# A change to a kernel

A Trainium2 kernel in Tile. Each change is traced through the code before it is run; then its result is given, and at the end why.

## The inputs

From the reference program:

~~~python
D_MODEL = 2048
BATCH = 1
SEQ = 256
DEPTH = 1
HEAD_DIM = 128
ATTN_GROUPS = ((128, 1), (512, 4), (2048, 16))
N_GROUPS = 3
ATTN_HEADS_PER_GROUP = 8
ATTN_QKV_WIDTH = N_GROUPS * ATTN_HEADS_PER_GROUP * HEAD_DIM
ATTN_OUT_WIDTH = ATTN_HEADS_PER_GROUP * HEAD_DIM
HGRN_HEADS = 8
HGRN_KEY_DIM = 128
HGRN_VAL_DIM = 128
HGRN_WIDTH = HGRN_HEADS * HGRN_KEY_DIM
HGRN_CHUNK = 64
ROPE_THETA = 10000.0
NORM_EPS = 1e-6
D_FF = -(-8 * D_MODEL // (3 * 256)) * 256
IN_COLS = 3 * ATTN_QKV_WIDTH + 4 * HGRN_WIDTH + 2 * D_MODEL
kernel_name = "hybrid_dilated_attn_hgrn2_gated_block"
_drawn_inputs = setup_inputs
def setup_inputs(seed: int = 0) -> dict:
    key = jax.random.key(seed)
    ks = jax.random.split(key, 16)
    f32 = jnp.float32
    def w(k, shape, fan_in):
        return jax.random.normal(k, shape, f32) * (fan_in ** -0.5)
    def gain(k, shape):
        return 1.0 + 0.02 * jax.random.normal(k, shape, f32)
    return {
        "x": jax.random.normal(ks[0], (BATCH, SEQ, D_MODEL), f32),
        "w_in": w(ks[1], (DEPTH, D_MODEL, IN_COLS), D_MODEL),
        "w_attn_branch": w(ks[2], (DEPTH, ATTN_OUT_WIDTH, D_MODEL), ATTN_OUT_WIDTH),
        "w_hgrn_branch": w(ks[3], (DEPTH, HGRN_HEADS * HGRN_VAL_DIM, D_MODEL), HGRN_HEADS * HGRN_VAL_DIM),
        "w_mix_out": w(ks[4], (DEPTH, D_MODEL, D_MODEL), D_MODEL),
        "hgrn_lower_bounds": 0.1 * jax.random.normal(ks[5], (DEPTH + 1, HGRN_WIDTH), f32),
        "hgrn_norm_gain": gain(ks[6], (DEPTH, HGRN_HEADS * HGRN_VAL_DIM)),
        "norm_mix_pre": gain(ks[7], (DEPTH, D_MODEL)),
        "norm_mix_post": gain(ks[8], (DEPTH, D_MODEL)),
        "w_ffn_gate_up": w(ks[9], (DEPTH, D_MODEL, 2 * D_FF), D_MODEL),
        "w_ffn_down": w(ks[10], (DEPTH, D_FF, D_MODEL), D_FF),
        "norm_ffn_pre": gain(ks[11], (DEPTH, D_MODEL)),
        "norm_ffn_post": gain(ks[12], (DEPTH, D_MODEL)),
    }
def setup_inputs(seed=0):
    import zlib
    import numpy as np
    out = dict(_drawn_inputs(seed))
    spreads = {}
    factors = {'hgrn_lower_bounds': 5.505,
     'hgrn_norm_gain': 3.56,
     'norm_mix_post': 3.467,
     'norm_ffn_pre': 3.494,
     'norm_ffn_post': 5.042}
    for name, (base, spread) in spreads.items():
        noise = np.random.default_rng([zlib.crc32(name.encode()), seed]).standard_normal(out[name].shape)
        drawn = base * np.exp(spread * noise) if base else spread * noise
        out[name] = __import__('jax').numpy.asarray(drawn.astype(out[name].dtype))
    for name, factor in factors.items():
        out[name] = (out[name] * factor).astype(out[name].dtype)
    return out
~~~

## The kernel

This version passes the check below. Parts that the changes do not touch are left out, as marked.

~~~python
from collections import deque
from contextlib import ExitStack
from itertools import product
import numpy as np
import concourse.bacc as bacc
import concourse.bass as bass
import concourse.tile as tile
from concourse import mybir
from concourse._compat import with_exitstack
from concourse.bass_utils import run_bass_kernel_spmd
from concourse.masks import make_identity
F32 = mybir.dt.float32
F32R = mybir.dt.float32r
I32 = mybir.dt.int32
AF = mybir.ActivationFunctionType
OP = mybir.AluOpType
P = 128
S = 256
D = 2048
KD = D // P
FF = 5632
KF = FF // P
HD = 128
HW = 1024
EPS = 1e-6
QSCALE = HD ** -0.5
LEVELS = (1, 2, 4, 8, 16, 32)
COL_Q, COL_K, COL_V = 0, 3072, 6144
COL_QR, COL_FR, COL_IR, COL_GR = 9216, 10240, 11264, 12288
COL_GA, COL_GB = 13312, 15360
H7 = (0, 1, 2)
PLAIN = [(m, 0) for m in range(KD // 2)]
GATE_UP = [(3, 0), (4, 0), (0, 1), (5, 0), (1, 1), (6, 0), (2, 1), (7, 0)]
MIX = [
# ... lines 35 to 38 left out
PLACE = (0, 2, 1, 3)
DOWN = [[(m, m in by7) for m in range(KF // 2)] for by7 in (range(4, 20, 3), range(3, 19, 3))]
N_F, N_RAW, N_SPLIT, AHEAD, WARM, BRIDGE = 15, 3, 3, 2, 8, 6
class Block:
    def __init__(self, kind, w, nk, col, xs, evac, pre=None, mid=None, post=None):
        self.kind, self.w, self.nk, self.col = kind, w, nk, col
        self.xs, self.evac = xs, evac
        self.pre, self.mid, self.post = pre, mid, post
        self.per = 4 if kind == "W" else 2
        self.width = 1024 // self.per
        self.steps = nk // self.per
        self.banks = None
class Wide:
    def __init__(self, w, cols, order, xs, seven, evac, flip, prep=None, pre=None, mid=None,
                 turn=None, halves=False):
        self.w, self.cols, self.order, self.xs, self.seven = w, cols, order, xs, seven
        self.evac, self.flip, self.prep, self.pre, self.mid = evac, flip, prep, pre, mid
        self.turn, self.halves, self.post = turn, halves, None
        self.last7 = max((i for i, (m, s) in enumerate(order) if s), default=None)
        self.bank, self.open, self.rest = {}, set(), None
class Joined:
    def __init__(self, first, second):
        self.parts, self.n = (first, second), first.shape[-1]
    def __getitem__(self, at):
        rows, c = at
        if c.stop <= self.n:
            return self.parts[0][rows, c]
        return self.parts[1][rows, c.start - self.n : c.stop - self.n]
@with_exitstack
def tile_hybrid_block(ctx: ExitStack, tc: tile.TileContext, t, out):
    nc = tc.nc
    PSUM = bass.MemoryType.PSUM
    cpool = ctx.enter_context(tc.tile_pool(name="cpool", bufs=1, reuse_waits="tile"))
    stream = ctx.enter_context(tc.tile_pool(name="stream", bufs=1, reuse_waits="tile"))
    rpool = ctx.enter_context(tc.tile_pool(name="rpool", bufs=1, reuse_waits="tile"))
    hpool = ctx.enter_context(tc.tile_pool(name="hpool", bufs=1, reuse_waits="tile"))
    accp = ctx.enter_context(tc.tile_pool(name="accp", bufs=4, space=PSUM))
    auxp = ctx.enter_context(tc.tile_pool(name="auxp", bufs=4, space=PSUM))
    ctx.enter_context(tc.manual_schedule())
    serial = [0]
    def nm(s):
        serial[0] += 1
        return f"{s}_{serial[0]}"
    def rslot(s):
        return rpool.tile([P, 1024], F32R, tag="r", bufs=16, name=nm(s))
    def hslot(s):
        return hpool.tile([P, 2, 512], F32, tag="h", bufs=4, name=nm(s))
    def aux():
        return auxp.tile([P, 512], F32, tag="aux", name=nm("aux"))
    def acc_bank():
        return accp.tile([P, 512], F32, tag="acc", name=nm("acc"))
    def p3(s, dtype, n, bufs, tag=None):
        return wide_pool[-1].tile([P, n], dtype, tag=tag or s, bufs=bufs, name=nm(s))
    def small(s, n=8, bufs=6):
        return cpool.tile([P, n], F32, tag=f"small{n}", bufs=bufs, name=nm(s))
    def mm(ps, lhsT, rhs, start, stop):
        nc.tensor.matmul(ps, lhsT, rhs, start=start, stop=stop, skip_group_check=True)
    def rsqrt_mean(dst, ss, n, bias=None):
        w = ss.shape[-1]
        v, y, a = (small(s)[:, :w] for s in ("v", "y", "a"))
        bias = bias or (eps[:, 0:1], eps[:, 1:2])
        nc.scalar.activation(y, ss, AF.Ln, scale=1.0 / n, bias=bias[0])
        nc.scalar.activation(y, y, AF.Exp, scale=-0.5)
        nc.vector.tensor_scalar(v, ss, -0.5 / n, bias[1], op0=OP.mult, op1=OP.add)
        if w == 1:
            nc.vector.scalar_tensor_tensor(out=a, in0=y, scalar=v, in1=y, op0=OP.mult, op1=OP.mult)
        else:
            nc.vector.tensor_mul(a, y, y)
            nc.vector.tensor_mul(a, a, v)
        nc.vector.scalar_tensor_tensor(
            out=dst, in0=a, scalar=1.5, in1=y, op0=OP.add, op1=OP.mult
        )
    warm = cpool.tile([P, 512], mybir.dt.bfloat16, name="warm")
    nc.vector.memset(warm, 0.0)
    ones = cpool.tile([P, P], F32, name="ones")
    nc.gpsimd.memset(ones, 1.0)
    ident = cpool.tile([P, P], F32, name="ident")
    make_identity(nc, ident)
    eps = cpool.tile([P, 16], F32, name="eps")
    nc.gpsimd.memset(eps[:, 0:1], EPS)
    nc.gpsimd.memset(eps[:, 1:2], -0.5 * EPS)
    rowg = cpool.tile([48, P], F32, name="rowg")
    nc.scalar.dma_start(rowg[0:16], t["norm_mix_pre"][0].rearrange("(a p) -> a p", p=P))
    nc.gpsimd.dma_start(rowg[16:32], t["norm_ffn_pre"][0].rearrange("(a p) -> a p", p=P))
    nc.gpsimd.dma_start(
        rowg[32:48], t["hgrn_lower_bounds"].rearrange("l (a p) -> (l a) p", p=P)
    )
    nc.scalar.preload_act_table_set("natural_log_exp_and_others")
    colg = cpool.tile([P, 48], F32, name="colg")
    r1c = cpool.tile([P, 2], F32, name="r1c")
    rzc = cpool.tile([P, 2], F32, name="rzc")
    r2c = cpool.tile([P, 2], F32, name="r2c")
    r3c = cpool.tile([P, 2], F32, name="r3c")
    rowb = cpool.tile([P, S], F32, name="rowb")
    dram = ctx.enter_context(
        tc.tile_pool(name="dram", bufs=1, space=bass.MemoryType.DRAM, reuse_waits="tile")
    )
    ph1 = ExitStack()
    kp = ph1.enter_context(tc.tile_pool(name="kp", bufs=1, reuse_waits="tile"))
    amask = kp.tile([P, 2, 512], F32, name="amask")
    lmask = kp.tile([P, len(LEVELS), 64], F32, name="lmask")
    tabs = kp.tile([P, 4, S], F32, name="tabs")
    lb = kp.tile([P, 120], F32, name="lb")[:, :8]
    lb1 = kp.tile([P, 8], F32, name="lb1")
    ph0 = ExitStack()
    wide_pool = [ph0.enter_context(tc.tile_pool(name="p0", bufs=1, reuse_waits="tile"))]
    cs = wide_pool[0].tile([P, 2, S], F32, name="cs")
    gainr = wide_pool[0].tile([P, HW], F32, name="gainr")
    fp = []
    def fslot(s):
        return fp[0].tile([P, 1024], F32, tag="f", bufs=N_F, name=nm(s))
    def ptile(s):
        pool, n = (wide_pool[-1], 2) if wide_pool else (fp[0], 5)
        return pool.tile([P, 512], F32, tag="p", bufs=n, name=nm(s))
    def end_phase0():
        flush(evacs)
        ph0.close()
        wide_pool.pop()
        fp.append(ph1.enter_context(tc.tile_pool(name="fp", bufs=1, reuse_waits="tile")))
        attnT.append(Split("attnT", 8))
        recT.append(Split("recT", 8))
    blocks, chunks, wides, steps = [], [], [], []
    items_pre = {}
    items, slots, loaded = [], [], [0]
    def add(*args, **kw):
        b = Block(*args, **kw)
        blocks.append(b)
        for c in range(b.steps):
            j = len(chunks)
            if c % 2 == 0:
                slots.append(lambda j=j: load_pair(j))
            items.append((chunks, j, len(slots) - 1))
            chunks.append([b, c, None, None, None])
    def add_wide(w, nk, col, xs, ev, post=None):
        for i in range(2):
            add("W", w, nk, col + 256 * i, xs, both_halves(ev, i), post=post if i == 0 else None)
    def both_halves(ev, i):
        def go(banks):
            s = ptile("sum").rearrange("p (h t) -> p h t", h=2)
            for n, ps in enumerate(banks):
                nc.scalar.activation(s[:, n, :], ps[:, S:], AF.Copy)
            for n, ps in enumerate(banks):
                nc.vector.tensor_add(s[:, n, :], ps[:, :S], s[:, n, :])
            yield from ev(i, s)
        return go
    def add_wide_block(*args, **kw):
        b = Wide(*args, **kw)
        wides.append(b)
        for i in range(len(b.order)):
            n = len(steps)
            slots.append(lambda n=n: load_wide(n))
            items.append((steps, n, len(slots) - 1))
            steps.append([b, i, None, None])
    def load_upto(n):
        while loaded[0] <= min(n, len(slots) - 1):
            slots[loaded[0]]()
            loaded[0] += 1
    def raw_slot():
        return stream.tile([P, 2048], F32, tag="raw", bufs=N_RAW, name=nm("raw"))
    def load_pair(j):
        raw = raw_slot()
        for i in range(2):
            b, c = chunks[j + i][:2]
            dst = chunks[j + i][2] = raw[:, i * 1024 : (i + 1) * 1024]
            rows = b.per * P
            src = b.w[c * rows : (c + 1) * rows, b.col : b.col + b.width]
            nc.sync.dma_start(
                dst.rearrange("p (k c) -> p k c", k=b.per),
                src.rearrange("(k p) c -> p k c", p=P),
            )
    def load_wide(n, pieces=None):
# ... lines 210 to 215 left out
        raw = steps[n][2]
        for g, ks in pieces or ((0, (0, 1)), (1, (0, 1))):
            at = g * 1024 + ks[0] * 512
            src = b.w[
                (2 * m + ks[0]) * P : (2 * m + ks[-1] + 1) * P, b.cols[g] : b.cols[g] + 512
            ]
            nc.sync.dma_start(
                raw[:, at : at + 512 * len(ks)].rearrange("p (k c) -> p k c", k=len(ks)),
                src.rearrange("(k p) c -> p k c", p=P),
            )
    pre, pre_in = {}, {}
    def weight_sums(jobs):
        for n in jobs:
            x = fp[0].tile([P, 2048], F32, tag="pre", bufs=1, name=nm("pre"))
# ... lines 230 to 246 left out
            pre[n] = dram.tile([P, 2048], F32, name=nm("presum"))
            nc.scalar.dma_start(pre[n], x)
            yield
    def fetch_sums(i):
        if i < len(items) and items[i][0] is steps:
            n = items[i][1]
            if n in pre:
                pre_in[n] = [rslot("s").bitcast(F32) for _ in range(2)]
                for h in range(2):
                    nc.sync.dma_start(pre_in[n][h], pre[n][:, h * 1024 : (h + 1) * 1024])
    def ahead_of_time():
        if fp and back:
            advance(back)
    def split(i):
        if i < len(items):
            kind, n = items[i][:2]
            (split_wide if kind is steps else split_chunk)(n)
    def prepare(i):
        split(i + AHEAD)
        fetch_sums(i + AHEAD + 2)
        if i + AHEAD < len(items):
            load_upto(items[i + AHEAD][2] + N_RAW)
    def multiply(i):
        kind, n = items[i][:2]
        if kind is chunks:
            multiply_chunk(n)
            return
        b, c = steps[n][:2]
        def between():
            if b.mid:
                b.mid(c)
                prepare(i)
            advance_lanes()
        multiply_wide(n, between=between)
    def wslot():
        return stream.tile([P, 2048], F32R, tag="w", bufs=N_SPLIT, name=nm("w"))
    def split_chunk(j):
        raw, w = chunks[j][2], wslot()
        chunks[j][3:] = wh, wl = w[:, :1024], w[:, 1024:]
        nc.scalar.activation(wh, raw, AF.Copy)
        nc.vector.tensor_sub(wl, raw, wh.bitcast(F32))
    def split_first(n, at):
        b, i, raw = steps[n][:3]
        if steps[n][3] is None:
            steps[n][3] = wslot(), p3("wl", F32R, 2048, 3)
        hi, lo = steps[n][3]
        c = slice(at * 512, (at + 1) * 512)
        nc.scalar.activation(hi[:, c], raw[:, c], AF.Copy)
        nc.vector.tensor_sub(lo[:, c], raw[:, c], hi[:, c].bitcast(F32))
    def multiply_chunk(j, sides=(0, 1)):
# ... lines 297 to 300 left out
        for s in sides:
            if s == 1 and c == 0 and b.mid:
                b.mid()
            for kk in range(b.per):
                k = b.per * c + kk
                first, last = k == 0, k == b.nk - 1
                xh, xl, both = b.xs(k)
                if b.kind == "N":
                    ps = b.banks[s]
                    sh, sl = (x[:, s * P : (s + 1) * P] for x in (xh, xl))
                    mm(ps, sh, wh[:, kk, :], first, False)
                    mm(ps, sh, wl[:, kk, :], False, False)
                    mm(ps, sl, wh[:, kk, :], False, last)
                    continue
                h, l = (w[:, kk, s * P : (s + 1) * P] for w in (wh, wl))
                pair = [(b.banks[s], h, both), (b.banks[s][:, :S], l, xh)]
                for i, (ps, x, y) in enumerate(pair if k % 2 == 0 else pair[::-1]):
                    mm(ps, x, y, first and i == 0, last and i == 1)
    def split_wide(n):
        b, i, raw = steps[n][:3]
# ... lines 321 to 323 left out
        if (b, i) == spare:
            hi = p3("spare", F32R, 2048, 1, "sum")
            lo = Joined(p3("spare", F32R, 1536, 4, "d"), p3("spare", F32R, 512, 4, "d"))
            nc.scalar.activation(hi, raw, AF.Copy)
            for c in (slice(0, 1536), slice(1536, 2048)):
                nc.vector.tensor_sub(lo[:, c], raw[:, c], hi[:, c].bitcast(F32))
# ... lines 330 to 332 left out
        if not by7:
            for c in (slice(0, 1024), slice(1024, 2048)) if b.halves else (slice(0, 2048),):
                nc.scalar.activation(hi[:, c], raw[:, c], AF.Copy)
                next(prep, None)
                nc.vector.tensor_sub(lo[:, c], raw[:, c], hi[:, c].bitcast(F32))
# ... lines 338 to 340 left out
        if by7 == 2:
            for c, x in zip((slice(0, 1024), slice(1024, 2048)), pre_in.pop(n)):
                nc.scalar.activation(hi[:, c], x, AF.Copy)
                nc.vector.tensor_sub(lo[:, c], x, hi[:, c].bitcast(F32))
            dhi, dlo = p3("dh", F32R, 1536, 4, "d"), p3("dl", F32R, 1536, 4, "d")
            nc.scalar.activation(dhi, d, AF.Copy)
            nc.vector.tensor_sub(dlo, d, dhi.bitcast(F32))
            steps[n][3] = hi, lo, dhi, dlo
            return
        s = p3("sum", F32, 2048, 1)
        nc.vector.tensor_sub(
            s[:, :1024].rearrange("p (a c) -> p a c", a=2),
            raw[:, 512:1536].rearrange("p (a c) -> p a c", a=2),
            raw[:, None, :512].to_broadcast([P, 2, 512]),
        )
        nc.scalar.activation(hi[:, :1024], s[:, :1024], AF.Copy)
        nc.vector.tensor_add(s[:, 1024:1536], raw[:, 512:1024], s[:, 512:1024])
        nc.vector.tensor_sub(s[:, 1536:], raw[:, 1536:], s[:, 1024:1536])
        nc.scalar.activation(hi[:, 1024:], s[:, 1024:], AF.Copy)
        next(prep, None)
        dhi, dlo = p3("dh", F32R, 1536, 4, "d"), p3("dl", F32R, 1536, 4, "d")
        nc.scalar.activation(dhi, d, AF.Copy)
        for c in (slice(0, 1024), slice(1024, 2048)):
            nc.vector.tensor_sub(lo[:, c], s[:, c], hi[:, c].bitcast(F32))
# ... lines 365 to 367 left out
    def multiply_wide(n, sides=(0, 1), groups=(0, 1), between=lambda: None):
        b, i = steps[n][:2]
        m, by7 = b.order[i]
        def bank(key, side):
            if key not in b.bank:
                b.bank[key] = acc_bank() if b.flip != (side == 1) else aux()
            return b.bank[key]
        def prod(key, x, w, j, last=False):
            ps = bank(key, 0 if type(key) is tuple else 1)
            wh, wl = (v[:, j * 512 : (j + 1) * 512] for v in w)
            mm(ps, x[0], wh, key not in b.open, False)
            mm(ps, x[0], wl, False, False)
            mm(ps, x[1], wh, False, last)
            b.open.add(key)
        def act_of(s, k):
            return [x[:, s * P : (s + 1) * P] for x in b.xs(2 * m + k)[:2]]
# ... lines 384 to 397 left out
        t, d, sums = w[:2], w[2:], b.seven(m)
        at = PLACE if by7 == 2 else range(4)
        last = i == b.last7
        def by_raw():
            prod((0, 1), act_of(0, 1), d, 2)
            prod((0, 0), sums(3), d, 0)
            prod("p1", act_of(0, 0), d, 1, last)
        def by_sums():
            prod("p6", sums(1), t, at[2], last)
            prod("p5", sums(0), t, at[1], last)
            prod("p7", sums(2), t, at[0], last)
            prod((1, 1), act_of(1, 1), t, at[3])
        first, second = (by_raw, by_sums) if b.prep or last else (by_sums, by_raw)
        first()
        between()
        second()
    def gather(b):
        e = {k: p3("e", F32, 512, 6) for k in ((0, 1), (1, 1), (0, 0), (1, 0))}
        x = b.bank
        nc.scalar.activation(e[0, 1], x["p1"], AF.Copy)
        nc.vector.tensor_add(e[1, 1], x["p6"], e[0, 1])
        nc.vector.tensor_add(e[0, 0], x["p5"], e[1, 1])
        nc.vector.tensor_add(e[1, 0], x["p7"], e[0, 0])
        nc.vector.tensor_add(e[1, 1], x["p7"], e[1, 1])
        b.rest = e
# ... lines 423 to 435 left out
    def sums_of(dst):
        return lambda n: (dst[:, 0, n, :], dst[:, 1, n, :])
    x7, y7 = {}, {}
    def pair_sums(src, out, slot, pairs=H7):
        for m in pairs:
            f = ptile("f").rearrange("p (k t) -> p k t", k=2)
            x = src.slots[m]
            nc.vector.tensor_add(f, x[:, :, 0, :].bitcast(F32), x[:, :, 1, :].bitcast(F32))
            dst = slot().rearrange("p (z n t) -> p z n t", z=2, n=4)
            yield
            for part in seven_sums(f, dst):
                yield
                part()
            out[m] = sums_of(dst)
            yield
    class Split:
        def __init__(self, s, nk, slot=rslot):
            self.flat = [slot(s) for _ in range(nk // 2)]
            self.slots = [x.rearrange("p (k z t) -> p k z t", k=2, z=2) for x in self.flat]
            self.there = set()
        def __call__(self, k):
            x = self.slots[k // 2]
            both = self.flat[k // 2][:, k % 2 * 512 : k % 2 * 512 + 512]
            return x[:, k % 2, 0, :], x[:, k % 2, 1, :], both
        def f32(self, k):
            return self(k)[0].bitcast(F32)
        def put(self, n, src):
            self.high(n, src)
            self.low(n, src)
        def high(self, n, src):
            nc.scalar.activation(self.slots[n][:, :, 0, :], src, AF.Copy)
        def low(self, n, src):
            x = self.slots[n]
            nc.vector.tensor_sub(x[:, :, 1, :], src, x[:, :, 0, :].bitcast(F32))
            self.there.add(n)
        def after(self, q):
            def x(k):
                while k // 2 not in self.there:
                    advance(q)
                return self(k)
            return x
        def turned(self, src, n0, n):
            for i in range(n):
                ps = aux()
                for kk in range(2):
                    for b in range(2):
                        at = kk * S + b * P
                        c = (2 * i + kk) * P
                        nc.tensor.transpose(ps[:, at : at + P], src[:, b, c : c + P], ident)
                yield
                self.put(n0 + i, ps.rearrange("p (k t) -> p k t", k=2))
                yield
    def transpose_in(src, gcol, dst, c, apart=False):
        ps = []
        for k in (2 * c, 2 * c + 1):
            if apart or not ps:
                bank = aux()
            ps.append(bank[:, :S] if apart else bank[:, (k % 2) * S : (k % 2 + 1) * S])
            for b in range(2):
                nc.tensor.transpose(
                    ps[-1][:, b * P : (b + 1) * P],
                    src[k // 4][:, b, (k % 4) * P : (k % 4 + 1) * P],
                    ident,
                )
        def high(kk):
            k = 2 * c + kk
            nc.scalar.activation(dst(k)[0], ps[kk], AF.Copy, scale=gcol[:, k : k + 1])
        def low(kk):
            k = 2 * c + kk
            nc.vector.scalar_tensor_tensor(
                out=dst(k)[1], in0=ps[kk], scalar=gcol[:, k : k + 1],
                in1=dst.f32(k), op0=OP.mult, op1=OP.subtract,
            )
        if apart:
            return high, low
        high(0), high(1), low(0), low(1)
    def row_broadcast(dst, rc):
        ds = [small("diag", P, 2) for _ in range(2)]
        for b in range(2):
            nc.vector.tensor_scalar(ds[b], ident, rc[:, b : b + 1], None, op0=OP.mult)
        yield
        yield
        yield
        ps = aux()
        for b in range(2):
            mm(ps[:, b * P : (b + 1) * P], ones[:, :P], ds[b], True, True)
        yield
        nc.scalar.activation(dst, ps[:, :S], AF.Copy)
    def by_rows(row, n):
        return row[:, None, :].to_broadcast([P, n, S])
    evacs, turns, lanes, queue = deque(), deque(), [deque(), deque()], deque()
    back = deque()
    ready = set()
    def advance(q):
        if q:
            try:
                next(q[0])
            except StopIteration:
                q.popleft()
                return
    def flush(q):
        while q:
            advance(q)
    def advance_lanes():
        for lane in lanes:
            if not lane and queue:
                lane.append(queue.popleft())
            advance(lane)
    def flush_lanes():
        while queue or any(lanes):
            advance_lanes()
    xt = [hslot("x") for _ in range(4)]
    xv = t["x"][0].rearrange("(b p) c -> p b c", p=P)
    xT = Split("xT", KD)
    def load_x(j, lo=0, hi=512):
        nc.sync.dma_start(xt[j][:, :, lo:hi], xv[:, :, j * 512 + lo : j * 512 + hi])
    def sumsq(dst, pieces):
        for j, x in enumerate(pieces):
            for b in range(2):
                junk = ptile("junk")
                nc.scalar.activation(
                    junk, x[:, b, :], AF.Square, accum_out=dst[:, 4 * b + j : 4 * b + j + 1]
                )
                yield
    def add_parts(dst, ss):
        nc.vector.tensor_reduce(
            dst, ss.rearrange("p (b j) -> p b j", b=2), op=OP.add, axis=mybir.AxisListType.X
        )
    def opening():
        ss, s2 = small("ss"), small("s2")
        yield from sumsq(ss, xt)
        nc.sync.dma_start(gainr, t["hgrn_norm_gain"].to_broadcast([P, HW]))
        nc.sync.dma_start(cs, t["rope"])
        add_parts(s2[:, :2], ss)
# ... lines 570 to 575 left out
        for _ in range(24):
# ... lines 577 to 582 left out
        nc.sync.dma_start(amask, t["amask"])
        nc.sync.dma_start(lmask, t["lmask"])
    def bounds():
        for _ in range(2):
            yield
        ps = aux()
        nc.tensor.transpose(ps[:, :48], rowg, ident[:48, :48])
        yield
        nc.vector.tensor_copy(colg[:, 16:48], ps[:, 16:48])
# ... lines 592 to 605 left out
    def keep_warm(n):
        ps = aux()
        for _ in range(n):
            mm(ps, warm[:, :P], warm, True, True)
    def start():
        keep_warm(WARM)
        ps = aux()
        nc.tensor.transpose(ps[:, :16], rowg[:16], ident[:16, :16])
        nc.vector.tensor_copy(colg[:, :16], ps[:, :16])
        high, low = transpose_in(xt, colg, xT, 0, True)
        for kk in range(2):
            high(kk)
            low(kk)
            split_first(0, kk)
        keep_warm(BRIDGE)
# ... lines 621 to 625 left out
    def more_x(c):
        if 0 < c < KD // 2 - 1:
            transpose_in(xt, colg, xT, c + 1)
        if c == 2:
            lanes[1].append(pair_sums(xT, x7, lambda: rslot("so")))
    fT, qT, gN, iN = {}, {}, {}, {}
    def evac_f(half):
        def ev(i, src):
            while "lb" not in ready:
                yield
            if i == 0:
                fT[half] = fslot("f").rearrange("p (h t) -> p h t", h=4)
            dst = fT[half]
            d = dst[:, 2 * i : 2 * i + 2, :]
# ... lines 640 to 649 left out
    def evac_qr(half, then=None):
        def ev(i, src):
            if i == 0:
                qT[half] = fslot("q").rearrange("p (h t) -> p h t", h=4)
            d = qT[half][:, 2 * i : 2 * i + 2, :]
            s = ptile("sig").rearrange("p (h t) -> p h t", h=2)
            nc.vector.tensor_mul(d, src, by_rows(rowb, 2))
            nc.scalar.activation(s, d, AF.Sigmoid)
            yield
            nc.vector.tensor_mul(d, d, s)
            if i == 1 and then:
                then()
        return ev
    def totals(b, then):
        while "r1c" not in ready:
            yield
        keys = ((0, 0), (0, 1), (1, 0), (1, 1))
        if b.rest:
            for key in keys:
                nc.vector.tensor_add(b.rest[key], b.bank[key], b.rest[key])
            yield
        for key in keys:
            then(key, b.rest[key] if b.rest else b.bank[key])
            if key == (0, 1):
                yield
    waits = {}
    def stored(names, func):
        def ev(b):
            def then(key, src):
                s, g = key
                e = b.rest[key] if b.rest else eslot()
                nc.scalar.activation(e, src, func, scale=r1c[:, s : s + 1])
                if names[g] not in waits:
                    waits[names[g]] = dram.tile([S, 512], F32, name=nm("waits"))
                nc.scalar.dma_start(waits[names[g]][s * P : (s + 1) * P, :], e)
            return totals(b, then)
        return ev
    def evac_i(b):
        def then(key, src):
            s, g = key
            if s == 0:
                iN[g] = hslot("v")
            nc.scalar.activation(iN[g][:, s, :], src, AF.Copy, scale=r1c[:, s : s + 1])
        return totals(b, then)
    def evac_g(b):
        def then(key, src):
            s, g = key
            if s == 0:
                gN[g] = hslot("g")
            d = gN[g][:, s, :]
            nc.scalar.activation(d, src, AF.Silu, scale=r1c[:, s : s + 1])
            nc.vector.tensor_mul(d, d, gainr[:, g * 512 : (g + 1) * 512])
            if key == (1, 1):
                nc.scalar.preload_act_table_set("sigmoid_and_others")
        return totals(b, then)
    def nslot(s):
        return fslot(s).rearrange("p (b c) -> p b c", b=2)
    def fetch(dst, key, rows, **sizes):
        nc.sync.dma_start(dst, waits[key].rearrange(rows, **sizes))
    def fetch_values(half):
        for g in range(3):
            vN[half, g] = nslot("v")
            fetch(vN[half, g], ("v", g, half), "(j two) c -> j two c", two=2)
    def fetch_gate(key, slot):
        def go():
            gates[key] = slot("gate")
            fetch(gates[key], key, "(b p) c -> p b c", p=P)
        return go
    qkT, vN = {}, {}
    def evac_rope(key, tab, then=None):
        cos = tabs[:, tab, :]
        sin = tabs[:, tab + 1, :]
        def ev(i, src):
            if i == 0:
                qkT[key] = fslot("qk").rearrange("p (h t) -> p h t", h=4)
            yield
            w = ptile("w").rearrange("p (h t) -> p h t", h=2)
            for o, n in ((0, 64), (64, 0)):
                nc.vector.tensor_mul(
                    w[o : o + 64], src[n : n + 64],
                    sin[n : n + 64, None, :].to_broadcast([64, 2, S]),
                )
            yield
# ... lines 733 to 743 left out
    def attention(half, h):
        o = None
        for par in range(2):
            own = slice(par * P, (par + 1) * P)
            ps = aux()
            for g in range(3):
                q, k = qkT["q", half, g], qkT["k", half, g]
                if g == 0:
                    mm(ps[:, :S], q[:, h, own], k[:, h, :], True, True)
                else:
                    mm(ps[:, P * (g + 1) : P * (g + 2)], q[:, h, own], k[:, h, own], True, True)
            yield
            p = ptile("p")
            m = small("m")
            nc.vector.tensor_tensor_reduce(
                out=p, in0=ps, in1=amask[:, par, :], scale=1.0, scalar=3e38,
                op0=OP.add, op1=OP.min, accum_out=m[:, 0:1],
            )
            nc.scalar.activation(p, p, AF.Exp, scale=-1.0, bias=m[:, 0:1], accum_out=m[:, 1:2])
            yield
            nc.vector.reciprocal(m[:, 2:3], m[:, 1:2])
            nc.vector.tensor_scalar(p, p, m[:, 2:3], None, op0=OP.mult)
            yield
            yield
            ps = aux()
            for c in range(4):
                cols = slice(c * P, (c + 1) * P)
                nc.tensor.transpose(ps[:, cols], p[:, cols], ident)
            yield
            pt = ptile("pt")
            nc.scalar.activation(pt, ps, AF.Copy)
            yield
            if o is None:
                o = aux()
            for c in range(4):
                v = vN[half, max(c - 1, 0)][:, c if c < 2 else par, h * P : (h + 1) * P]
                mm(o[:, own], v, pt[:, c * P : (c + 1) * P], c == 0, c == 3)
            yield
        hi, lo, _ = attnT[0](4 * half + h)
        ov = o[:, :S].rearrange("p (two j) -> p two j", two=2)
        nc.scalar.activation(hi.rearrange("p (j two) -> p two j", two=2), ov, AF.Copy)
        nc.vector.tensor_sub(
            lo.rearrange("p (j two) -> p two j", two=2), ov,
            attnT[0].f32(4 * half + h).rearrange("p (j two) -> p two j", two=2),
        )
        yield
    def recurrence(half):
        q, f, g = qT[half], fT[half], gN[half]
        q = q.rearrange("p h t -> p (h t)")
        f = f.rearrange("p h t -> p (h t)")
        def spans(x, w):
            return x.rearrange("p (n w) -> p n w", w=w)
        kk, at, x = fslot("kk"), fslot("at"), fslot("x")
        nc.gpsimd.memset(at, 0.0)
        nc.scalar.preload_act_table_set("natural_log_exp_and_others")
        nc.vector.tensor_scalar(kk, f, -1.0, 1.0, op0=OP.mult, op1=OP.add)
        yield
        nc.vector.tensor_mul(x, q, kk)
        yield
        nc.vector.tensor_mul(q, q, f)
        yield
        ps = aux()
        for e in range(8):
            mm(ps[:, e : e + 1], x[:, e * P : (e + 1) * P], ones[:, 0:1], True, True)
        yield
        nc.vector.copy_predicated(
            at.rearrange("p (e t) -> p e t", e=8),
            ident[:, None, :].to_broadcast([P, 8, P]).bitcast(I32),
            ps[:, :8, None].to_broadcast([P, 8, P]),
        )
        ends, used, end = fslot("end"), 0, f
        for lev, w in enumerate(LEVELS):
            ps = aux()
            for e in range(8):
                es = slice(e * P, (e + 1) * P)
                mm(
                    spans(ps[:, e * 64 : (e + 1) * 64], w), kk[:, es],
                    spans(q[:, es], 2 * w)[:, :, w:], True, True,
                )
            yield
            nc.vector.copy_predicated(
                at.rearrange("p (e n w) -> p e n w", e=8, w=2 * w)[:, :, :, w:],
                lmask[:, lev, :].rearrange("p (n w) -> p n w", w=w)[:, None, :, :]
                .to_broadcast([P, 8, 64 // w, w]).bitcast(I32),
                ps.rearrange("p (e n w) -> p e n w", e=8, w=w),
            )
            n = 1024 // (2 * w)
            end = spans(end, 2)
            for x, l, r in ((kk, slice(0, w), 1), (q, slice(w, 2 * w), 0)):
                y = spans(x, 2 * w)[:, :, l]
                nc.vector.tensor_mul(y, y, end[:, :, r : r + 1].to_broadcast([P, n, w]))
            new = ends[:, used : used + n]
            used += n
            nc.vector.tensor_mul(new, end[:, :, 0], end[:, :, 1])
            end = new
            yield
            yield
        qe, ke = (x.rearrange("p (e c t) -> p e c t", e=8, c=2) for x in (q, kk))
        ps = aux()
        for e in range(8):
            mm(ps[:64, e * 64 : (e + 1) * 64], ke[:, e, 0, :], qe[:, e, 1, :], True, True)
        yield
        nc.scalar.activation(
            at.rearrange("p (e t) -> p e t", e=8)[:64, :, 64:],
            ps[:64].rearrange("p (e t) -> p e t", e=8), AF.Copy,
        )
        end = spans(end, 2)
        for x, c in ((ke, 0), (qe, 1)):
            nc.vector.tensor_mul(
                x[:, :, c, :], x[:, :, c, :],
                end[:, :, 1 - c : 2 - c].to_broadcast([P, 8, 64]),
            )
        yield
        yield
        ps = aux()
        qh, kh = (x.rearrange("p (h t) -> p h t", h=4) for x in (q, kk))
        for h in range(4):
            mm(ps[:, h * P : (h + 1) * P], kh[:, h, :P], qh[:, h, P:], True, True)
        yield
        a2 = ptile("a2")
        nc.scalar.activation(a2, ps, AF.Copy)
        yield
        v = iN[half]
        ath = at.rearrange("p (h t) -> p h t", h=4)
        o = [aux(), aux()]
        for h in range(4):
            hs = slice(h * P, (h + 1) * P)
            mm(o[0][:, hs], ath[:, h, :P], v[:, 0, hs], True, True)
            mm(o[1][:, hs], a2[:, hs], v[:, 0, hs], True, False)
            mm(o[1][:, hs], ath[:, h, P:], v[:, 1, hs], False, True)
        yield
        ss, rr = small("ss"), small("rr")
# ... lines 876 to 885 left out
        yield
        rt = fslot("rt").rearrange("p (b c) -> p b c", b=2)
        for i in range(2):
            for h in range(4):
# ... lines 890 to 896 left out
        for j in range(2):
            ps = aux()
            for h in range(2):
                for i in range(2):
                    hs = slice((2 * j + h) * P, (2 * j + h + 1) * P)
                    nc.tensor.transpose(
                        ps[:, h * S + i * P : h * S + (i + 1) * P], rt[:, i, hs], ident
                    )
            recT[0].put(2 * half + j, ps.rearrange("p (h t) -> p h t", h=2))
# ... lines 906 to 908 left out
    def evac_gate(key):
        def go(banks):
            d = gates[key] = hslot("gate")
            for i in range(2):
                nc.scalar.activation(
                    d[:, i, :], banks[i], AF.Sigmoid, scale=r1c[:, i : i + 1]
                )
                yield
        return go
    yT = []
    part = {}
    def evac_rec_branch(j):
        def go(banks):
            part[j] = rslot("part").bitcast(F32).rearrange("p (b c) -> p b c", b=2)
            for i in range(2):
                nc.vector.tensor_mul(part[j][:, i, :], banks[i], gates["r", j][:, i, :])
                yield
        return go
    def evac_attn_branch(j):
        def go(banks):
            if not yT:
                yT.append(Split("yT", KD))
            y = gates["a", j]
            for i in range(2):
                nc.vector.tensor_mul(y[:, i, :], banks[i], y[:, i, :])
                nc.vector.tensor_add(y[:, i, :], y[:, i, :], part[j][:, i, :])
                yield
            turns.append(yT[0].turned(y, 2 * j, 2))
        return go
    zg, hx, gpost, zss = {}, {}, [], []
    h_t, hT = {}, []
    def begin_mix():
# ... lines 941 to 943 left out
        for j in range(2):
            gpost.append(rslot("gpost").bitcast(F32))
            nc.scalar.dma_start(
                gpost[j],
                t["norm_mix_post"][:, j * 1024 : (j + 1) * 1024].to_broadcast([P, 1024]),
            )
        for j in range(4):
            hx[j] = rslot("hx").bitcast(F32).rearrange("p (b c) -> p b c", b=2)
            nc.scalar.dma_start(hx[j], xv[:, :, j * 512 : (j + 1) * 512])
    def mix_sum(j, i, b):
        f = b.rest[i, j % 2]
        nc.vector.tensor_add(f, b.bank[i, j % 2], f)
    def mix_square(j, i, b):
        sq = zss[0][:, 4 * i + j : 4 * i + j + 1]
        nc.scalar.activation(ptile("junk"), b.rest[i, j % 2], AF.Square, accum_out=sq)
    def mix_gain(j, i, b):
        if j not in zg:
            zg[j] = p3("zg", F32, 1024, 4, "so").rearrange("p (b c) -> p b c", b=2)
        nc.vector.tensor_mul(
            zg[j][:, i, :], b.rest[i, j % 2],
            gpost[j // 2][:, (j % 2) * 512 : (j % 2 + 1) * 512],
        )
    def evac_mix(b):
        parts = [(j, i) for i in range(2) for j in range(2)]
        for j, i in parts:
            mix_sum(j, i, b)
        yield
        for j, i in parts:
            mix_square(j, i, b)
            mix_gain(j, i, b)
            yield
    def residual(j, lo=0, hi=512, sides=(0, 1), spread=True):
        if j not in h_t:
            h_t[j] = hslot("h")
        h = h_t[j]
        for i in sides:
            z, x, r = zg[j][:, i, lo:hi], hx[j][:, i, lo:hi], rzc[:, i : i + 1]
            if i == 1 and spread:
                nc.scalar.activation(z, z, AF.Copy, scale=r)
                nc.gpsimd.tensor_add(h[:, i, lo:hi], z, x)
            else:
                nc.vector.scalar_tensor_tensor(
                    out=h[:, i, lo:hi], in0=z, scalar=r, in1=x, op0=OP.mult, op1=OP.add
                )
    def residual_of(m, sides=(0, 1), spread=True):
        residual(m // 2, m % 2 * 256, m % 2 * 256 + 256, sides, spread)
    def turn_side(m, s):
        ps = aux()
        for kk in range(2):
            c = (m % 2 * 2 + kk) * P
            nc.tensor.transpose(
                ps[:, kk * P : (kk + 1) * P], h_t[m // 2][:, s, c : c + P], ident
            )
        t = slice(s * P, (s + 1) * P)
        for kk in range(2):
            k = 2 * m + kk
            nc.scalar.activation(
                hT[0](k)[0][:, t], ps[:, kk * P : (kk + 1) * P], AF.Copy,
                scale=colg[:, 16 + k : 17 + k],
            )
        for kk in range(2):
# ... lines 1005 to 1012 left out
        def mix(s, g, which=(0, 1)):
            for k in which:
                multiply_wide(n + k, (s,), (g,))
        def norm(s, base):
            rsqrt_mean(rzc[:, s : s + 1], zss[0][:, 4 * s + 3 : 4 * s + 4], D, base)
        def ffn(m, s, between=lambda: None):
            multiply_wide(n + 2 + m, (s,), (0,))
            between()
            multiply_wide(n + 2 + m, (s,), (1,))
        def turn(m, s):
            return lambda: turn_side(m, s)
# ... lines 1024 to 1068 left out
    def more_h(c):
        if c + 1 < KD // 2:
            transpose_in(h_t, colg[:, 16:32], hT[0], c + 1)
        if c == 3:
            mix_gain(3, 1, wides[last_mix])
            residual_of(6)
            residual_of(7)
            lanes[0].append(second_norm())
# ... lines 1077 to 1091 left out
    def end_phase1():
        ph1.close()
        p3 = ctx.enter_context(tc.tile_pool(name="p3", bufs=1, reuse_waits="tile"))
        wide_pool.append(p3)
    def eslot(s="e"):
        return p3(s, F32, 512, 6, "e")
    act_t, h7 = [], {}
    def turn_act(u):
        x = rslot("act").bitcast(F32)
        dst = x.rearrange("p (k t) -> p k t", k=4)
        for i in range(2):
            ps = aux() if now[0].flip else acc_bank()
            for kk in range(2):
                for s in range(2):
                    at, c = kk * S + s * P, (2 * i + kk) * P
                    nc.tensor.transpose(ps[:, at : at + P], u[s][:, c : c + P], ident)
            nc.scalar.activation(
                dst[:, 2 * i : 2 * i + 2, :], ps.rearrange("p (k t) -> p k t", k=2), AF.Copy
            )
        act_t.append(dram.tile([P, 1024], F32, name=nm("acts")))
        nc.scalar.dma_start(act_t[-1], x)
    act_in, prepared = [], [0]
    def fetch_act(upto):
        while len(act_in) <= min(upto, 2 * len(act_t) - 1, KF // 2 - 1):
            x = rslot("act").bitcast(F32)
            nc.sync.dma_start(x, act_t[len(act_in) % (KF // 4)])
            act_in.append(x.rearrange("p (k t) -> p k t", k=4))
    now = [None]
    def evac_first(b):
        while "r2" not in ready:
            yield
        g, u = ([eslot(n) for _ in range(2)] for n in ("g", "u"))
        for s in range(2):
            nc.scalar.activation(g[s], b.bank[s, 0], AF.Silu, scale=r2c[:, s : s + 1])
        yield
        for s in range(2):
            nc.vector.tensor_mul(u[s], b.bank[s, 1], g[s])
        turns.append(u)
    def evac_ffn(b):
        e, x = b.rest, b.bank
        for key in ((0, 0), (0, 1), (1, 0), (1, 1)):
            nc.vector.tensor_add(e[key], x[key], e[key])
            s, g = key
            if g == 0:
                nc.scalar.activation(e[key], e[key], AF.Silu, scale=r2c[:, s : s + 1])
        yield
        for s in range(2):
            nc.vector.tensor_mul(e[s, 1], e[s, 1], e[s, 0])
        turns.append([e[0, 1], e[1, 1]])
    fss, fz, fpost, parts_of, a7 = [], {}, [], {}, {}
    def begin_down():
        nc.scalar.preload_act_table_set("natural_log_exp_and_others")
        fss.append(small("fss"))
        for j in range(2):
            fpost.append(rslot("fpost").bitcast(F32))
            nc.scalar.dma_start(
                fpost[j],
                t["norm_ffn_post"][:, j * 1024 : (j + 1) * 1024].to_broadcast([P, 1024]),
            )
# ... lines 1151 to 1166 left out
    def act(k):
        return parts_of[k // 2](k % 2)
    def down_sum(j, i, b):
        f = b.rest[i, j % 2]
        nc.vector.tensor_add(f, b.bank[i, j % 2], f)
    def down_square(j, i, b):
        sq, r2 = fss[0][:, 4 * i + j : 4 * i + j + 1], r2c[:, i : i + 1]
        nc.scalar.activation(ptile("junk"), b.rest[i, j % 2], AF.Square, scale=r2, accum_out=sq)
    def down_gain(j, i, b):
        if i == 0:
            fz[j] = p3("fz", F32, 1024, 4, "so").rearrange("p (b c) -> p b c", b=2)
        nc.vector.scalar_tensor_tensor(
            out=fz[j][:, i, :], in0=b.rest[i, j % 2], scalar=r2c[:, i : i + 1],
            in1=fpost[j // 2][:, (j % 2) * 512 : (j % 2 + 1) * 512],
            op0=OP.mult, op1=OP.mult,
        )
    def evac_down(b):
        parts = [(j, i) for i in range(2) for j in range(2)]
        for j, i in parts:
            down_sum(j, i, b)
        yield
        for j, i in parts:
            down_square(j, i, b)
            down_gain(j, i, b)
            yield
    def so_far_of(ss, i):
        b = small("base")
        nc.vector.tensor_reduce(
            b[:, 0:1], ss[:, 4 * i : 4 * i + 3], op=OP.add, axis=mybir.AxisListType.X
        )
        nc.vector.tensor_scalar(b[:, 0:1], b[:, 0:1], 1.0 / D, EPS, op0=OP.mult, op1=OP.add)
        nc.vector.tensor_scalar(b[:, 1:2], b[:, 0:1], -0.5, None, op0=OP.mult)
        return b[:, 0:1], b[:, 1:2]
# ... lines 1200 to 1209 left out
        def store(j, lo=0, hi=512, eng=nc.sync):
            z = fz[j][:, i, lo:hi]
            nc.vector.scalar_tensor_tensor(
                out=z, in0=z, scalar=r3, in1=h_t[j][:, i, lo:hi], op0=OP.mult, op1=OP.add
            )
            eng.dma_start(out[0, i * P : (i + 1) * P, j * 512 + lo : j * 512 + hi], z)
# ... lines 1216 to 1222 left out
    def start_recurrence():
        lanes[0].append(recurrence(0))
        lanes[0].append(recurrence(1))
    def start_attention(half):
        def go():
            queue.extend(attention(half, h) for h in range(4))
        return go
    def begin_branches():
        while ("rec", 1) not in ready:
            advance_lanes()
    def begin_wides():
        flush(lanes[0])
        flush(evacs)
        while 1 not in h7:
            advance(lanes[1])
    def more_y(c):
        if c == 3:
            lanes[1].append(y_sums())
    def y_sums():
        while not {0, 1} <= yT[0].there:
            yield
        yield from pair_sums(yT[0], y7, lambda: rslot("so"), (0, 1))
    def make_room(c):
        if c == 2:
            flush(evacs)
            flush(back)
            end_phase1()
# ... lines 1250 to 1278 left out
        key, slot = (("r", j), nslot) if j < 4 else (("a", j - 4), hslot)
# ... lines 1280 to 1325 left out
        kind, n, _ = items[i]
# ... lines 1327 to 1352 left out
        for _ in range(2):
# ... lines 1354 to 1374 left out
_INS = [
# ... lines 1376 to 1395 left out
    lmask = np.zeros((P, len(LEVELS), 64), np.float32)
    for lev, w in enumerate(LEVELS):
# ... lines 1398 to 1400 left out
def kernel(**inputs):
# ... lines 1402 to 1408 left out
    for name, a in arrays.items():
        args[name] = nc.dram_tensor(
            f"in_{name}", a.shape, mybir.dt.from_np(a.dtype), kind="ExternalInput"
        ).ap()
    out = nc.dram_tensor("out_0_dram", (1, S, D), F32, kind="ExternalOutput").ap()
# ... lines 1414 to 1418 left out
~~~

## The check

Each version is built for the chip and then run in the instruction-level simulator with its race detector on. The run must end, and the outputs must be finite and agree with the reference within bounds. A version can fail by a data race, a semaphore race, a deadlock, NaN or inf, wrong values, a read of memory that it has not written, or a refusal by the build. The simulator fills memory that was never written with NaN and refuses most reads of bytes that still belong to an earlier tile. Tile gives a tile its slot at its first write; tiles of one tag take their slots in the order in which the code first writes them, while other ready work may be reordered; a deadlock over slots is found when the kernel is built.

## Change 1, to the kernel above

~~~diff
--- before.py
+++ after.py
@@ -112,6 +112,8 @@
     nc.vector.memset(warm, 0.0)
     ones = cpool.tile([P, P], F32, name="ones")
     nc.gpsimd.memset(ones, 1.0)
+    onesr = cpool.tile([P, P], F32R, name="onesr")
+    nc.vector.tensor_copy(onesr, ones)
     ident = cpool.tile([P, P], F32, name="ident")
     make_identity(nc, ident)
     eps = cpool.tile([P, 16], F32, name="eps")
@@ -793,40 +795,72 @@
         f = f.rearrange("p h t -> p (h t)")
         def spans(x, w):
             return x.rearrange("p (n w) -> p n w", w=w)
-        kk, at, x = fslot("kk"), fslot("at"), fslot("x")
+        kk, at, ends = (fslot(n) for n in ("kk", "at", "end"))
+        hl = fp[0].tile([P, 1024], F32R, tag="f", bufs=N_F, name=nm("hl"))
+        hl = [(hl[:, :512], hl[:, 512:])]
         nc.gpsimd.memset(at, 0.0)
         nc.scalar.preload_act_table_set("natural_log_exp_and_others")
         nc.vector.tensor_scalar(kk, f, -1.0, 1.0, op0=OP.mult, op1=OP.add)
-        yield
-        nc.vector.tensor_mul(x, q, kk)
-        yield
+        used, end = 0, f
+        def high(c, n):
+            nc.scalar.activation(hl[c][0], ends[:, n * 512 : (n + 1) * 512], AF.Copy)
+        def low(c, n):
+            nc.vector.tensor_sub(
+                hl[c][1], ends[:, n * 512 : (n + 1) * 512], hl[c][0].bitcast(F32)
+            )
+        def added(c):
+            ps = aux()
+            for n in range(2):
+                mm(ps, onesr, hl[c][n], n == 0, n == 1)
+            return ps
+        def on_diagonal(c, ps):
+            nc.vector.copy_predicated(
+                at[:, c * 512 : (c + 1) * 512].rearrange("p (e t) -> p e t", e=4),
+                ident[:, None, :].to_broadcast([P, 4, P]).bitcast(I32),
+                ps.rearrange("p (e t) -> p e t", e=4),
+            )
+        yield
+        nc.vector.tensor_mul(ends, q, kk)
+        high(0, 0)
+        yield
+        hl.append([fp[0].tile([P, 512], F32R, tag="p", bufs=5, name=nm("hl")) for _ in range(2)])
+        low(0, 0)
+        high(1, 1)
         nc.vector.tensor_mul(q, q, f)
         yield
-        ps = aux()
-        for e in range(8):
-            mm(ps[:, e : e + 1], x[:, e * P : (e + 1) * P], ones[:, 0:1], True, True)
-        yield
-        nc.vector.copy_predicated(
-            at.rearrange("p (e t) -> p e t", e=8),
-            ident[:, None, :].to_broadcast([P, 8, P]).bitcast(I32),
-            ps[:, :8, None].to_broadcast([P, 8, P]),
-        )
-        ends, used, end = fslot("end"), 0, f
+        first = added(0)
+        low(1, 1)
+        nc.vector.tensor_mul(ends[:, 512:], spans(q, 2)[:, :, 1], spans(kk, 2)[:, :, 0])
+        yield
+        on_diagonal(0, first)
+        second = added(1)
+        high(0, 1)
+        yield
+        low(0, 1)
+        on_diagonal(1, second)
+        yield
         for lev, w in enumerate(LEVELS):
-            ps = aux()
-            for e in range(8):
+            ps = aux() if w > 1 else added(0)
+            for e in range(8) if w > 1 else ():
                 es = slice(e * P, (e + 1) * P)
                 mm(
-                    spans(ps[:, e * 64 : (e + 1) * 64], w), kk[:, es],
+                    spans(ps[: P - w, e * 64 : (e + 1) * 64], w), kk[:, e * P : (e + 1) * P - w],
                     spans(q[:, es], 2 * w)[:, :, w:], True, True,
                 )
             yield
-            nc.vector.copy_predicated(
-                at.rearrange("p (e n w) -> p e n w", e=8, w=2 * w)[:, :, :, w:],
-                lmask[:, lev, :].rearrange("p (n w) -> p n w", w=w)[:, None, :, :]
-                .to_broadcast([P, 8, 64 // w, w]).bitcast(I32),
-                ps.rearrange("p (e n w) -> p e n w", e=8, w=w),
-            )
+            if w < 32:
+                nc.vector.copy_predicated(
+                    at[: P - w].rearrange("p (e n w) -> p e n w", e=8, w=2 * w)[:, :, :, w:],
+                    lmask[: P - w, lev, :].rearrange("p (n w) -> p n w", w=w)[:, None, :, :]
+                    .to_broadcast([P - w, 8, 64 // w, w]).bitcast(I32),
+                    ps[: P - w].rearrange("p (e n w) -> p e n w", e=8, w=w),
+                )
+            for n in range(2) if w == 32 else ():
+                nc.scalar.activation(
+                    at[64 * n : 64 * n + 32].rearrange("p (e n w) -> p e n w", e=8, w=w)[:, :, 2 * n + 1, :],
+                    ps[64 * n : 64 * n + 32].rearrange("p (e n w) -> p e n w", e=8, w=w)[:, :, n, :],
+                    AF.Copy,
+                )
             n = 1024 // (2 * w)
             end = spans(end, 2)
             for x, l, r in ((kk, slice(0, w), 1), (q, slice(w, 2 * w), 0)):
~~~

### Trace

1. The diff, hunk by hunk.
   - `onesr`: a new `[P, P]` F32R tile in `cpool`, 512 bytes per partition, copied from `ones`.
   - Recurrence head: `x` goes. `ends` is made earlier and `hl` takes a tag "f" tile. Two tag "p" tiles are appended later. Helpers `high`, `low`, `added` and `on_diagonal` are new.
   - The eight one-column matmuls become `added(0)` and `added(1)`, one aux bank each.
   - Levels: w = 1 uses `added(0)`; w = 2..32 use `P - w` output rows; w = 32 replaces the mask copy by two ScalarE copies.

2. `onesr`. `nc.vector.tensor_copy(onesr, ones)` follows `nc.gpsimd.memset(ones, 1.0)`. Tile orders VectorE behind GpSimd through the tracked write. The value 1.0 is exact in F32R, and the matmul reads a tile produced as F32R. The first reader is `added`, far later.

3. Space. Printed bytes per partition:
   - `cpool`: 1024 + 512 + 512 + 64 + 512 + 192 + 4·32 + 1024 + small8 192 + small128 1024 = 5184.
   - `stream`: 6·8192 = 49152. `rpool`: 65536. `hpool`: 16384.
   - `kp`: 4096 + 1536 + 4096 + 480 + 32 = 10240.
   - `fp`: 15·4096 + 5·2048 + 8192 = 79872.
   
   The sum is 226368 before and 226880 after. The Trainium skill's SBUF page gives 229376 active bytes and 16 KiB of descriptor scratch, which leaves 212992. The passing code is already above 212992, so this build reserves less scratch; the setting would sit in the left-out part of `kernel`. Against 229376 the new sum leaves 2496 bytes. It closes on printed numbers, with a residue of doubt about the scratch and unseen tags.

4. Diagonal values. `ends = q * kk` is written before `tensor_mul(q, q, f)`, as `x` was. Chunk 0 is `ends[:, 0:512]`, split by `high(0, 0)` on ScalarE and `low(0, 0)` on VectorE. `added(0)` sums the 128 partitions of the high half (start) and the low half (stop), so every row of the bank holds the sum for column t. `on_diagonal` takes row p, column t where `ident` is 1, which is p = t. The old code put the sum for column p into row p; the picked values are equal. Chunk c covers blocks 4c to 4c+3, and `at[:, c * 512 : ...]` covers the same four. The high part plus the F32R low residue carries much more precision than F32R alone.

5. Does overwriting `ends[:, 512:]` spoil chunk 1? `high(1, 1)` reads it one yield earlier, and `low(1, 1)` is traced just before the overwriting `tensor_mul(ends[:, 512:], ...)`. Tile sees both reads as accesses of the same tile before the write and makes the write wait. `hl[1]` keeps both halves until `added(1)`. Nothing of chunk 1 is lost.

6. Does refilling `hl[0]` collide with the first matmuls? `first = added(0)` is traced before `high(0, 1)`, so the write on ScalarE waits for the TensorE reads, and `low(0, 1)` follows the new high half. Level 0 then calls `added(0)` on the refilled pair.

7. Level w = 1. `spans(q, 2)[:, :, 1]` is 512 odd columns, already times f; `spans(kk, 2)[:, :, 0]` is the even ones, not yet scaled. The product column e·64 + n is q at 2n+1 times kk at 2n, whose partition sum is the entry at row 2n, column 2n+1. `ps` viewed `(e n w)` with w = 1 has that index. Every row holds the same value, so the result is right only if the mask picks row 2n. The lmask loop body is left out; level 1 pairs neighbours, and in the old product other rows would have been other pairs, so the mask had to pick that row already. Row 127 is odd and never a source, so `at[: 127]` loses nothing.

8. `ends` as the level buffer. Level 0 writes columns 0..511, last read by `low(0, 0)`. Level 1 writes 512..767, read earlier by `high(0, 1)` and `low(0, 1)`. The total is 512+256+128+64+32+16 = 1008 of 1024. The tracked accesses order these writes.

9. Levels 2 to 16. For w = 2 the stationary operand is `kk[:, e * P : (e + 1) * P - 2]`, giving 126 output rows; the moving one is `[P, 32, 2]`, 64 columns. The bank is read at `ps[: 126]`, exactly the written rows. For w = 16, 112 rows are written and read. Sources lie in first halves, so the highest is 127 − w, the last row kept. Each matmul starts and stops alone in its own columns, so clearing the bank's bits harms no sum.

10. Level 32. 96 rows are written. The copies read rows 0..31 and 64..95, all inside them. `at` viewed `(e n w)` with w = 32 is four groups: n = 0 writes group 1 (columns 32..63), n = 1 writes group 3 (96..127). `ps` groups 0 and 1 are those targets. Every first-half source times every second-half target of a 64 chunk belongs to this level, so no mask is needed. ScalarE may read PSUM and write SBUF, at starts 0 and 64. After the loop n is reassigned to 16 before use.

11. Aux banks. `first` is read by `on_diagonal(0, first)` before `second = added(1)` is written, and `second` is read before level 0's bank. The recurrence holds one aux bank at a time here, as the removed block did.

12. Tag "p", five slots. At the worst printed moment an evacuation holds `sum` plus `w` or `sig`, lane 1 holds one of `p` or `pt`, and the recurrence holds two `hl` tiles: five. Only the front of `evacs` runs, so no second `sum` is live. `hl[1]` is released by `added(1)`, whose operands are all earlier work. No cycle shows, though part of `evac_rope` is left out.

13. Tag "f", fifteen slots. Four tiles are allocated as before, but `ends` and `hl` overlap until level 0, where `x` was dead before `end`. For the second recurrence the printed holders are `fT` and `qT` (2), the four here, six `qkT` and three `vN`: fifteen. The schedule of those fetches is left out, so this is tight but shows no cycle.

14. Two more yields per recurrence only delay; `begin_branches` loops until `("rec", 1)` is ready, and `begin_wides` flushes `lanes[0]`.

15. Weighing. Indices, row counts and orders close. The riskiest new access is the reuse of `ends[:, 512:]`, closed by `low(1, 1)` being traced before the overwrite. Remaining doubts are slot pressure on tags "f" and "p" and the 512 bytes. The forecast is a pass.

Verdict before the run: it passes the check (chance of passing: 77 in 100).

### Result

The version passed the check.

## Why change 1 passed

A near version deadlocked:

~~~text
DeadlockException: Deadlock detected!
Tile x_524_3558 (needed by I-3586, InstTensorTensor from kernel.py::820) is waiting for a slot of tag 'h' of pool 'hpool' (bufs=4); all of that tag's slots are held by g_91_603, g_92_606, v_421_2731, v_422_2733.
Tile raw_528_3567 (needed by I-3568, InstDMACopy from kernel.py::207) is waiting for a slot of tag 'raw' of pool 'stream' (bufs=3); all of that tag's slots are held by raw_502_3405, raw_511_3462, raw_515_3506.
If the tiles on a line above must be live at the same time, raise bufs= for their tag or give some of them another tag.
  line 1448, in kernel: with tile.TileContext(nc) as tc:
~~~

From that version to this one:

~~~diff
--- before.py
+++ after.py
@@ -797,47 +797,47 @@
             return x.rearrange("p (n w) -> p n w", w=w)
         kk, at, ends = (fslot(n) for n in ("kk", "at", "end"))
-        x = hslot("x").rearrange("p b c -> p (b c)")
-        hl = [
-            hpool.tile([P, 2, 512], F32R, tag="h", bufs=4, name=nm("hl")),
-            fp[0].tile([P, 2, 512], F32R, tag="f", bufs=N_F, name=nm("hl")),
-        ]
+        hl = fp[0].tile([P, 1024], F32R, tag="f", bufs=N_F, name=nm("hl"))
+        hl = [(hl[:, :512], hl[:, 512:])]
         nc.gpsimd.memset(at, 0.0)
         nc.scalar.preload_act_table_set("natural_log_exp_and_others")
         nc.vector.tensor_scalar(kk, f, -1.0, 1.0, op0=OP.mult, op1=OP.add)
         used, end = 0, f
-        def high(c, n, src):
-            nc.scalar.activation(hl[c][:, 0, :], src[:, n * 512 : (n + 1) * 512], AF.Copy)
-        def low(c, n, src):
+        def high(c, n):
+            nc.scalar.activation(hl[c][0], ends[:, n * 512 : (n + 1) * 512], AF.Copy)
+        def low(c, n):
             nc.vector.tensor_sub(
-                hl[c][:, 1, :], src[:, n * 512 : (n + 1) * 512], hl[c][:, 0, :].bitcast(F32)
+                hl[c][1], ends[:, n * 512 : (n + 1) * 512], hl[c][0].bitcast(F32)
             )
         def added(c):
             ps = aux()
             for n in range(2):
-                mm(ps, onesr, hl[c][:, n, :], n == 0, n == 1)
+                mm(ps, onesr, hl[c][n], n == 0, n == 1)
             return ps
-        yield
-        nc.vector.tensor_mul(x, q, kk)
-        high(0, 0, x)
-        high(1, 1, x)
-        yield
-        nc.vector.tensor_mul(q, q, f)
-        nc.vector.tensor_mul(ends[:, 512:], spans(q, 2)[:, :, 1], spans(kk, 2)[:, :, 0])
-        low(0, 0, x)
-        yield
-        low(1, 1, x)
-        ps = [added(0)]
-        yield
-        ps.append(added(1))
-        high(0, 1, ends)
-        for c in range(2):
+        def on_diagonal(c, ps):
             nc.vector.copy_predicated(
                 at[:, c * 512 : (c + 1) * 512].rearrange("p (e t) -> p e t", e=4),
                 ident[:, None, :].to_broadcast([P, 4, P]).bitcast(I32),
-                ps[c].rearrange("p (e t) -> p e t", e=4),
-            )
-            if c == 0:
-                low(0, 1, ends)
-                yield
+                ps.rearrange("p (e t) -> p e t", e=4),
+            )
+        yield
+        nc.vector.tensor_mul(ends, q, kk)
+        high(0, 0)
+        yield
+        hl.append([fp[0].tile([P, 512], F32R, tag="p", bufs=5, name=nm("hl")) for _ in range(2)])
+        low(0, 0)
+        high(1, 1)
+        nc.vector.tensor_mul(q, q, f)
+        yield
+        first = added(0)
+        low(1, 1)
+        nc.vector.tensor_mul(ends[:, 512:], spans(q, 2)[:, :, 1], spans(kk, 2)[:, :, 0])
+        yield
+        on_diagonal(0, first)
+        second = added(1)
+        high(0, 1)
+        yield
+        low(0, 1)
+        on_diagonal(1, second)
+        yield
         for lev, w in enumerate(LEVELS):
             ps = aux() if w > 1 else added(0)
~~~

The most fragile place is where the recurrence gets its temporary space. The message supplies the rule: a tile waits for a slot of its tag, and here all four of tag "h" were taken.

In the near version `x = hslot("x")` and the first `hl` tile both drew on that tag. Its holders were `g_91_603`, `g_92_606`, `v_421_2731` and `v_422_2733`, by their names the tiles of `gN` and `iN` for both halves. The code shows why the values cannot leave first: `v = iN[half]` is read only by the matmuls into `o`, near the end of the recurrence whose opening `nc.vector.tensor_mul(x, q, kk)` wanted the slot. So x waited on tiles that its own later work must release. The gate's reader is left out. The second line, on `raw_528_3567`, is likely a consequence: weight loads stalled behind the blocked work.

This version takes no "h" slot there. `nc.vector.tensor_mul(ends, q, kk)` puts the product into `ends`, one half pair goes to a tag "f" tile, and the other to two tag "p" tiles, dead after `added(1)`. The upper half of `ends` is reused only after `low(1, 1)`. The pass shows that tags "f" and "p" had room. It is a simulator result; no chip was run.

The trace in hindsight. The forecast was right. Steps 12 and 13 decided it, since they counted the slots of tags "p" and "f" that the recurrence now uses. Recounting gives the same figures: five "p" tiles, fifteen "f" tiles, 226880 bytes, 1008 columns of `ends`, and two more yields. The trace never said that tag "h" is full of `gN` and `iN` at this point, which is the near version's fault. Step 13 also leaves out the `nslot` gates, whose timing is in left-out lines. Step 3 rested on the left-out scratch setting, step 7 on the left-out mask body, step 12 on part of `evac_rope`, and step 13 on the fetch schedule. The pass settles all four doubts for this build: the space fits, and neither tag deadlocks.

To carry over. When temporaries in a staged routine move to another pool tag, list who holds that tag's slots at the first write and whether any holder is released only by a later line of the same routine.
